# A change to a kernel

A Trainium2 kernel in raw Bass for eight cores. Each change is traced through the code before it is run; then its result is given, and at the end why.

## The inputs

From the reference program:

~~~python
D_MODEL = 1024
BATCH = 8
SEQ = 2048
DEPTH = 1
DEC_BATCH = 16
DEC_SEQ = 16
PAST_LEN = 4096
CHUNK = 64
MIX_WIDTH = D_MODEL
RET_WIDTH = MIX_WIDTH // 2
HG_WIDTH = MIX_WIDTH - RET_WIDTH
RET_HEADS = 4
RET_DK = RET_WIDTH // RET_HEADS
RET_DV = RET_WIDTH // RET_HEADS
HG_HEADS = 4
HG_DK = HG_WIDTH // HG_HEADS
HG_DV = HG_WIDTH // HG_HEADS
IN_WIDTH = 4 * RET_WIDTH + 4 * HG_WIDTH
ROPE_THETA = 10000.0
EPS = 1e-6
kernel_name = "hybrid_retention_hgrn2_stream_step"
def setup_inputs(seed: int = 0) -> dict:
    key = jax.random.key(seed)
    ks = jax.random.split(key, 9)
    x_prompt = jax.random.normal(ks[0], (BATCH, SEQ, D_MODEL), jnp.float32)
    x_sample = jax.random.normal(ks[1], (DEC_BATCH, DEC_SEQ, D_MODEL), jnp.float32)
    state_ret = 0.5 * jax.random.normal(ks[2], (DEPTH, DEC_BATCH, RET_HEADS, RET_DK, RET_DV), jnp.float32)
    state_hgrn = 0.3 * jax.random.normal(ks[3], (DEPTH, DEC_BATCH, HG_HEADS, HG_DK, HG_DV), jnp.float32)
    w_in = jax.random.normal(ks[4], (DEPTH, D_MODEL, IN_WIDTH), jnp.float32) * D_MODEL ** -0.5
    w_out = jax.random.normal(ks[5], (DEPTH, MIX_WIDTH, D_MODEL), jnp.float32) * MIX_WIDTH ** -0.5
    g_pre = 1.0 + 0.05 * jax.random.normal(ks[6], (DEPTH, D_MODEL), jnp.float32)
    g_post = 1.0 + 0.05 * jax.random.normal(ks[7], (DEPTH, D_MODEL), jnp.float32)
    lower_bounds = 0.1 * jax.random.normal(ks[8], (DEPTH + 1, HG_WIDTH), jnp.float32)
    return {"x_prompt": x_prompt, "x_sample": x_sample, "state_ret": state_ret, "state_hgrn": state_hgrn,
            "w_in": w_in, "w_out": w_out, "g_pre": g_pre, "g_post": g_post, "lower_bounds": lower_bounds}
~~~

## The kernel

This version passes the check below. Parts that the changes do not touch are left out, as marked.

~~~python
import sys
import numpy as np
from contextlib import ExitStack
import concourse.bass as bass
import concourse.mybir as mybir
from concourse.bass_utils import run_bass_kernel_spmd
F32 = mybir.dt.float32
BF16 = mybir.dt.bfloat16
ALU = mybir.AluOpType
AF = mybir.ActivationFunctionType
PE, ACT, DVE, POOL, SP = "pe", "act", "dve", "pool", "sp"
ENGS = (PE, ACT, DVE, POOL, SP)
D_MODEL = 1024
SEQ = 2048
DEC_SEQ = 16
PAST_LEN = 4096
EPS = 1e-6
N_CORES = 8
N_BANKS = 8
DMA_RATE = 310.0
DMA_RATE_0 = 230.0
HW_SHARE = 0.45
TR_SHARE = 0.08
class Bank:
    def __init__(self, reserve):
        self.reserve = reserve
        self.idx = 0
class Net:
    def __init__(self):
        self.t = 0.0
        self.queues = ([], [])
        self.coming = []
    def issue(self, t, soft, nbytes, op, tr):
        self.coming.append([max(t, self.t), 0 if soft else 1, float(nbytes), op, tr])
        self.coming.sort(key=lambda x: x[0])
# ... lines 36 to 68 left out
class Sched:
    def __init__(self):
        self.ops = []
        self.last_w = {}
        self.readers = {}
        self.jitter = None
    def op(self, eng, fn, reads=(), writes=(), dma_key=None, deps=()):
        oid = len(self.ops)
        d = set(deps)
        for b in reads:
            w = self.last_w.get(b)
            if w is not None:
                d.add(w)
        for b in writes:
            w = self.last_w.get(b)
            if w is not None:
                d.add(w)
            d.update(self.readers.get(b, ()))
        d.discard(oid)
        self.ops.append(dict(eng=eng, fn=fn, deps=d, dma_key=dma_key, sig=False, sem=None, val=0, line=sys._getframe(1).f_lineno,
                             writes=tuple(writes), banks=[b for b in dict.fromkeys(tuple(reads) + tuple(writes)) if isinstance(b, Bank)]))
        for b in reads:
            self.readers.setdefault(b, []).append(oid)
        for b in writes:
            self.last_w[b] = oid
            self.readers[b] = []
        return oid
    def estimate_costs(self):
        class _Ins:
            def then_inc(self, *a, **k):
                return self
        class _Fake:
            def __init__(self, eng):
                self.eng = eng
                self.cost = 0.0
                self.lat = 0.0
                self.port = False
                self.nbytes = 0
# ... lines 107 to 139 left out
                        nsb = sum(1 for a_ in ins_ if not a_.tensor.name.startswith("bank"))
                        if nsb == 2 or (nsb == 1 and len(ins_) == 1 and name in ("tensor_copy", "tensor_scalar") and
                                        ins_[0].dtype == F32 and not out.tensor.name.startswith("bank")):
# ... lines 143 to 177 left out
    def bank(self, reserve=0):
        v = Bank(reserve)
        return v
    def list_schedule(self):
# ... lines 182 to 204 left out
        for i, o in enumerate(ops):
            prio[i] += o.get("boost", 0.0)
        if self.jitter is not None:
            noise = np.random.RandomState(self.jitter[0]).uniform(-1.0, 1.0, n) * self.jitter[1]
            for i in range(n):
                prio[i] += float(noise[i])
        XLAT = 110.0
        WIN = 300.0
# ... lines 213 to 218 left out
        for i, o in enumerate(ops):
            if ndeps[i] == 0:
                avail[o["eng"]].append(i)
        free_t = {e: 900.0 for e in ENGS}
        cold, port_free = 0.0, 0.0
# ... lines 224 to 226 left out
        def free_bank(v):
            fr = [k for k in range(N_BANKS) if held[k] is None or left[held[k]] == 0]
            if len(fr) <= v.reserve:
                return None
            return min(fr, key=lambda k: (free_at[k], k))
        def landed(until):
            out = net.advance(until)
            for i, t in out:
                o = ops[i]
                t += o["lat"]
                o["t_land"] = t
                for sx in succ[i]:
                    ready_t[sx] = max(ready_t[sx], t + XLAT)
                    ndeps[sx] -= 1
                    if ndeps[sx] == 0:
                        avail[ops[sx]["eng"]].append(sx)
            return len(out)
        while done < n:
# ... lines 245 to 299 left out
            if o["port"]:
                port_free = fin + 40.0
            order[e].append(i)
            done += 1
            dlat = o["lat"]
# ... lines 305 to 313 left out
            for sx in succ[i]:
# ... lines 315 to 318 left out
                if ndeps[sx] == 0:
                    avail[ops[sx]["eng"]].append(sx)
        landed(1e9)
        self.est_makespan = max(max(free_t.values()), max(o.get("t_land", 0.0) for o in ops))
        return order
    def add_fillers(self, order, filler):
# ... lines 325 to 327 left out
        for i, o in enumerate(ops):
            for v in o["banks"]:
                users.setdefault(v, []).append(i)
        held = [None] * N_BANKS
        new = []
        prev_fin = ops[dep_op]["t_fin"] + 400.0
        nfill = [0]
        def put(cnt, deps, k):
            for _ in range(cnt):
                new.append(len(ops))
                ops.append(dict(eng=PE, fn=lambda e: fn(e, k), deps=deps, dma_key=None, sig=False, sem=None, val=0, line=0,
                                writes=(), banks=[], cost=fdur, lat=0.0, nbytes=0))
                nfill[0] += 1
        def done_at(d):
            return ops[d]["t_land"] if ops[d]["dma_key"] is not None else ops[d]["t_fin"]
        def idle_bank(t):
            best = None
            for k in range(N_BANKS):
                u = users[held[k]] if held[k] is not None else []
                f = max([done_at(d) for d in u], default=0.0)
                if f + 300.0 < t and (best is None or f < best[0]):
                    best = (f, k, u)
            return best
        for i in order[PE]:
            o = ops[i]
            gap = o["t_start"] - prev_fin
            if o["t_start"] < t_max:
                if gap > gap_min:
                    bk = idle_bank(prev_fin)
                    if bk is not None:
                        put(int((gap - margin) / fdur), {dep_op} | set(bk[2]), bk[1])
            elif gap > late_min:
                bk = idle_bank(prev_fin)
                if bk is not None:
                    chain = []
                    d = i
                    while True:
# ... lines 365 to 368 left out
                        if done_at(d) < prev_fin:
                            break
                        chain.append(d)
                    put(burst, {dep_op} | set(bk[2]), bk[1])
                    for d in reversed(chain[1:]):
                        put(burst, {dep_op, d} | set(bk[2]), bk[1])
            prev_fin = max(prev_fin, o["t_fin"])
            if o["allocs"] is not None:
                held[o["allocs"].idx] = o["allocs"]
            new.append(i)
        order[PE] = new
        self.n_fillers = nfill[0]
        return order
    def emit(self, nc, stack, reorder=True, filler=None):
# ... lines 383 to 402 left out
        esem = {e: stack.enter_context(nc.semaphore("sem_" + e)) for e in (PE, ACT, DVE, POOL)}
        dsem, dcount = {}, {}
        ecount = {e: 0 for e in ENGS}
        for i, o in enumerate(ops):
            if o["dma_key"] is not None:
                k = o["dma_key"]
                if k not in dsem:
                    dsem[k] = stack.enter_context(nc.semaphore("dsem%d" % len(dsem)))
# ... lines 411 to 440 left out
        def _(e):
            run(e, PE)
        @block.scalar
        def _(e):
            run(e, ACT)
        @block.vector
        def _(e):
            run(e, DVE)
        @block.gpsimd
        def _(e):
            run(e, POOL)
        @block.sync
        def _(e):
            run(e, SP)
def rsl(start, n):
    stop = start - n
    return slice(start, stop if stop >= 0 else None, -1)
def build_nc(limit=None, marks=None):
    nc = bass.Bass("TRN2", target_bir_lowering=False)
    def din(name, shape):
        return nc.dram_tensor(name, list(shape), F32, kind="ExternalInput").ap()
    def dout(name, shape):
        return nc.dram_tensor(name, list(shape), F32, kind="ExternalOutput").ap()
# ... lines 464 to 475 left out
    gl = din("gl", [128, 2, 4])
    yp = dout("yp", [SEQ, D_MODEL])
    ys = dout("ys", [2 * DEC_SEQ, D_MODEL])
    nrp = dout("nrp", [4, 128, 128])
    nhp = dout("nhp", [4, 128, 128])
    nrs = dout("nrs", [2, 4, 128, 128])
    nhs = dout("nhs", [2, 4, 128, 128])
    with ExitStack() as st:
        def sb(name, shape, dt):
            return st.enter_context(nc.sbuf_tensor(name, list(shape), dt))
        LS = 48
        NSLOT = 4
        CW = 129
        Wi = sb("Wi", [128, 8, 4096], BF16)
        Wo = sb("Wo", [128, 8, 1024], BF16)
        gpre = sb("gpre", [128, 1024], F32)
        gpost = sb("gpost", [128, 1024], F32)
        NROT, NQT, NQK = 3, 1, 3
        rot = [sb("rot%d" % i, [128, 192], F32) for i in range(NROT)]
# ... lines 495 to 502 left out
        xs = [sb("xs%d" % i, [128, 1024], F32) for i in range(2)]
        xr = [sb("xr%d" % i, [128, 1024], F32) for i in range(2)]
        xbf = [sb("xbf%d" % i, [128, 1024], BF16) for i in range(2)]
        mhalf = sb("mhalf", [128, 4], F32)
        ssx = sb("ssx", [128, 4], F32)
        rsx = sb("rsx", [128, 4], F32)
        xTs = [sb("xT%d" % i, [128, 8, 512], BF16) for i in range(2)]
        tA = [sb("tA%d" % i, [128, 512], F32) for i in range(2)]
        tB = [sb("tB%d" % i, [128, 512], F32) for i in range(2)]
        NF = 2
# ... lines 513 to 523 left out
        V = [sb("V%d" % i, [128, 1024], BF16) for i in range(NSLOT)]
        gate = [sb("gate%d" % i, [128, 1024], BF16) for i in range(NSLOT)]
        Kth = sb("Kth", [128, 512], BF16)
        AT = sb("AT", [128, 8, 128], BF16)
# ... lines 528 to 532 left out
        ogT = sb("ogT", [128, 8, 128], BF16)
        ss2 = sb("ss2", [128, 2], F32)
        rs2 = sb("rs2", [128, 1], F32)
        psum = [st.enter_context(nc.psum_tensor("bank%d" % i, [128, 512], F32)) for i in range(N_BANKS)]
        def pb(v):
            return psum[v.idx]
        def pbb(v):
            return psum[v.idx][:].bitcast(BF16)
        S = Sched()
        stores = []
        late_dma = []
        warm = sb("warm", [128, 1], F32)
        S.op(DVE, lambda e: e.memset(warm[:], 0.0), writes=["warm"])
        S.op(ACT, lambda e: e.activation(out=warm[:], in_=warm[:], func=AF.Tanh), reads=["warm"], writes=["warm"])
        S.op(POOL, lambda e: e.memset(ident[:], 1.0), writes=["ident"])
# ... lines 548 to 571 left out
        for i in range(NF):
            S.op(POOL, lambda e, i=i: e.memset(fG[i][:, :, CW - 1:CW], 1.0), writes=[("fG", i)])
        gid = S.op(SP, lambda e: e.dma_start(out=gpre[:], in_=g_pre), writes=["gpre"], dma_key="gpre")
        S.ops[gid]["boost"] = 19.5e6
        late_dma.append(S.op(SP, lambda e: e.dma_start(out=gpost[:], in_=g_post), writes=["gpost"], dma_key="gpost"))
        S.op(SP, lambda e: e.dma_start(out=tkT[:], in_=tk), writes=["tk"], dma_key="tk")
        S.op(SP, lambda e: e.dma_start(out=glT[:], in_=gl), writes=["glT"], dma_key="glT")
        S.op(SP, lambda e: e.dma_start(out=lbt[:], in_=lbs.rearrange("p (r h) -> p r h", r=2)), writes=["lbt"], dma_key="lbt")
        LBC = ["lbc0", "lbc1"]
        class Blk:
            pass
        def prompt_block(b):
            k = Blk()
            k.b, k.par, k.L, k.rows, k.nt, k.nch, k.cw, k.cl, k.ti, k.ns = b, b % 2, 128, 128, 512, 4, CW, 128, 0, 4
            k.xT = xTs[k.par]
            k.QT, k.KT = QTh[k.par], KTh[k.par]
            k.sample = False
            return k
        def sample_block():
            k = Blk()
            k.b, k.par, k.L, k.rows, k.nt, k.nch, k.cw, k.cl, k.ti, k.ns = 4, 0, 16, LS, LS, 2, 17, 16, 1, 1
            k.xT = xTs[0]
            k.QT, k.KT = QTh[0], KTh[0]
            k.sample = True
            return k
        nA = [0]
        first_norms = []
        def stage_A(k, j):
            i = nA[0]
            nA[0] += 1
            slot = i % 2
            L = k.rows
            xbuf, xkey = xs[slot], ("xs", slot)
            if i in (2, 3):
                xbuf, xkey = xr[slot], ("xr", slot)
            if k.sample:
                S.op(POOL, lambda e: e.memset(xbuf[0:LS, :], 0.0), writes=[xkey])
                S.op(SP, lambda e: e.dma_start(out=xbuf[0:16, :], in_=xsm[0:16, :]), writes=[xkey], dma_key=("xsm", 0))
                S.op(SP, lambda e: e.dma_start(out=xbuf[32:48, :], in_=xsm[16:32, :]), writes=[xkey], dma_key=("xsm", 1))
            else:
                t0 = (k.b * 4 + j) * 128
                xid = S.op(SP, lambda e: e.dma_start(out=xbuf[:], in_=xp[t0:t0 + 128, :]), writes=[xkey], dma_key=xkey)
                if i < 4:
                    S.ops[xid]["boost"] = 20e6 - 1e6 * i
                elif i < 6:
                    S.ops[xid]["deps"].add(S.last_w[('Wi', 5, 3)])
            n0 = len(S.ops)
            junk, jk = (xbf[slot], [("xbf", slot)]) if i >= 4 else (gate[i], [("gate", i, 0), ("gate", i, 512)])
            sq = i % 4
            S.op(ACT, lambda e: e.activation(out=junk[0:L, :], in_=xbuf[0:L, :], func=AF.Square, scale=1.0 / 32,
# ... lines 622 to 626 left out
            S.op(POOL, lambda e: e.tensor_tensor(out=rsx[0:L, sq:sq + 1], in0=ssx[0:L, sq:sq + 1],
                                                 in1=mhalf[0:L, 0:1], op=ALU.pow),
                 reads=[("ssx", sq), "mhalf"], writes=[("rsx", sq)])
            S.op(DVE, lambda e: e.scalar_tensor_tensor(out=xbf[slot][0:L, :], in0=xbuf[0:L, :], scalar=rsx[0:L, sq:sq + 1],
                                                       in1=gpre[0:L, :], op0=ALU.mult, op1=ALU.mult),
                 reads=[xkey, ("rsx", sq), "gpre"], writes=[("xbf", slot)])
            if i == 3:
                first_norms.append(len(S.ops) - 1)
            if (k.b >= 2 and not k.sample):
                S.op(SP, lambda e: e.dma_start_transpose(out=k.xT[:, :, j * 128:(j + 1) * 128], in_=xbf[slot][:, :]),
                     reads=[("xbf", slot)], writes=[("xT", k.par, j)], dma_key=("xtr", slot))
            else:
                T = S.bank()
                def tr(e):
                    ins = None
                    for kc in range(8):
                        ins = e.transpose(out=pbb(T)[:, kc * L:(kc + 1) * L], in_=xbf[slot][0:L, kc * 128:(kc + 1) * 128],
                                          identity=ident[0:L, 0:L])
                    return ins
                S.op(PE, tr, reads=[("xbf", slot), "ident"], writes=[T, ("xT", k.par, j)])
                S.op(ACT, lambda e: e.activation(out=k.xT[:, :, j * 128:j * 128 + L],
                                                 in_=pbb(T)[:, 0:8 * L].rearrange("p (k l) -> p k l", k=8), func=AF.Copy),
# ... lines 649 to 652 left out
        def WK(seg, q0=0, q1=4, nm="Wi"):
            return [(nm, seg, q) for q in range(q0, q1)]
        def proj_fm(k, col0, seg, claim):
            v = S.bank(reserve=RESP)
            nt = k.nt
            def mm(e):
                ins = None
                for kc in range(8):
                    ins = e.matmul(pb(v)[:, 0:nt], lhsT=Wi[:, kc, col0:col0 + 128], rhs=k.xT[:, kc, 0:nt],
                                   start=(kc == 0), stop=(kc == 7))
                return ins
            S.op(PE, mm, reads=WK(seg) + [("xT", k.par, j) for j in range(k.ns)], writes=[v] + claim)
            return v
        def proj_tm(k, j, seg, claim):
            v = S.bank(reserve=RESP)
            L = k.rows
            parts = 4 if (not k.sample and k.b == 0 and seg < 2) else 1
            for q in range(parts):
                k0, k1 = q * 8 // parts, (q + 1) * 8 // parts
                def mm(e, k0=k0, k1=k1):
                    ins = None
                    for kc in range(k0, k1):
                        ins = e.matmul(pb(v)[0:L, :], lhsT=k.xT[:, kc, j * 128:j * 128 + L], rhs=Wi[:, kc, seg * 512:(seg + 1) * 512],
                                       start=(kc == 0), stop=(kc == 7))
                    return ins
                S.op(PE, mm, reads=WK(seg, k0 // 2, k1 // 2) + [("xT", k.par, j)], writes=[v] + (claim if q == 0 else []))
            return v
        def lb_chain():
            S.op(DVE, lambda e: e.tensor_tensor(out=lbd[:], in0=lbt[:, 0, :], in1=lbt[:, 1, :], op=ALU.subtract),
                 reads=["lbt"], writes=["lbd"], deps=first_norms)
            S.op(ACT, lambda e: e.activation(out=lbd[:], in_=lbd[:], func=AF.Tanh, scale=0.5), reads=["lbd"], writes=["lbd"])
            S.op(DVE, lambda e: e.tensor_scalar(out=lbc[:, 0, :], in0=lbd[:], scalar1=0.25, scalar2=0.75, op0=ALU.mult, op1=ALU.add),
                 reads=["lbd"], writes=["lbc0"])
            S.op(DVE, lambda e: e.tensor_scalar(out=lbc[:, 1, :], in0=lbd[:], scalar1=-0.25, scalar2=0.25, op0=ALU.mult, op1=ALU.add),
                 reads=["lbd"], writes=["lbc1"])
        def set_ret_dec(k):
            for c in range(k.nch):
                S.op(DVE, lambda e, c=c: e.tensor_copy(out=decSs[k.par][:, c, 0:4], in_=glT[:, k.ti, :]),
                     reads=["glT"], writes=[("decS", k.par, c, h) for h in range(4)], deps=first_norms)
        nB = [0]
        def stage_B_hg(k, h):
            f = nB[0] % NF
            nB[0] += 1
            cl, nch, step = k.cl, k.nch, (1 if not k.sample else 2)
            G, R, SQ, IV = fG[f], fR[f], fQ, inv[f]
            def tok(t):
                return t[:, 0:k.nt].rearrange("p (c l) -> p c l", l=cl)[:, ::step, :]
            def pack(t):
                return t[:, 0:nch * cl].rearrange("p (c l) -> p c l", l=cl)
            v = proj_fm(k, 5 * 512 + h * 128, 5, [("fF", f)])
            S.op(ACT, lambda e: e.activation(out=pb(v)[:, 0:k.nt], in_=pb(v)[:, 0:k.nt], func=AF.Tanh, scale=0.5),
                 reads=[v], writes=[v])
            S.op(ACT, lambda e: e.activation(out=pb(v)[:, 0:k.nt], in_=pb(v)[:, 0:k.nt], func=AF.Identity, scale=lbc[:, 1, h:h + 1],
                                             bias=lbc[:, 0, h:h + 1]),
                 reads=[v] + LBC, writes=[v])
            st_ = cl * step
            for c in range(nch):
                S.op(DVE, lambda e, c=c: e.tensor_tensor_scan(out=G[:, c, rsl(cl - 1, cl)], data0=pb(v)[:, rsl(c * st_ + cl - 1, cl)], data1=zer[:, 0:cl],
                                                              initial=1.0, op0=ALU.mult, op1=ALU.add),
                     reads=[v, "zer"], writes=[("fG", f)] if c == 0 else [("fG", f, c)])
            gk = [("fG", f)] + [("fG", f, c) for c in range(1, nch)]
            S.op(DVE, lambda e: e.reciprocal(out=IV[:, 0:nch].unsqueeze(2), in_=G[:, 0:nch, 0:1]),
                 reads=gk, writes=[("inv", f)])
            S.op(ACT, lambda e: e.activation(out=decSs[k.par][:, 0:nch, 4 + h:5 + h], in_=G[:, 0:nch, 0:1], func=AF.Copy),
                 reads=gk, writes=[("decS", k.par, c, 4 + h) for c in range(nch)])
            S.op(POOL, lambda e: e.tensor_tensor(out=(tok(k.KT[:, 0, h, :]) if k.sample else k.KT[:, :, h, :]), in0=G[:, 0:nch, 1:cl + 1],
                                                 in1=G[:, 0:nch, 0:cl], op=ALU.subtract),
                 reads=gk, writes=[("KT", k.par, h)])
            for c in range(nch):
                S.op(DVE, lambda e, c=c: e.tensor_tensor_scan(out=pack(R)[:, c, :], data0=pb(v)[:, c * st_:c * st_ + cl], data1=zer[:, 0:cl],
                                                              initial=IV[:, c:c + 1], op0=ALU.mult, op1=ALU.add),
                     reads=[v, "zer", ("inv", f), ("fF", f)], writes=[("fR", f)] if c == 0 else [("fR", f, c)])
            v2 = proj_fm(k, 4 * 512 + h * 128, 4, ["fQ"])
            S.op(ACT, lambda e: e.activation(out=pack(SQ), in_=tok(pb(v2)), func=AF.Silu),
                 reads=[v2], writes=["fQ"])
            S.op(POOL, lambda e: e.tensor_tensor(out=tok(k.QT[:, h, :]), in0=pack(SQ), in1=pack(R), op=ALU.mult),
                 reads=["fQ", ("fR", f)] + [("fR", f, c) for c in range(1, nch)], writes=[("QT", k.par, h)])
        nT = [0]
        def stage_B_ret(k, j, sl, sq, rs_):
            L = k.rows
            T = S.bank()
            dsts = []
            for which in (0, 1):
                ts = nT[0] % 2
                nT[0] += 1
                v = proj_tm(k, j, which, [("tA", ts), ("tB", ts)] if k.sample or k.b else ["first"])
                cosb = rot[rs_][0:L, 0:64].unsqueeze(1).to_broadcast([L, 8, 64])
                sinb = rot[rs_][0:L, 64:192].rearrange("p (t d) -> p t d", t=2).unsqueeze(1).to_broadcast([L, 4, 2, 64])
                S.op(DVE, lambda e, v=v, ts=ts, cosb=cosb: e.tensor_tensor(out=tA[ts][0:L, :].rearrange("p (a d) -> p a d", d=64),
                                                                           in0=pb(v)[0:L, :].rearrange("p (a d) -> p a d", d=64),
                                                                           in1=cosb, op=ALU.mult),
                     reads=[v, ("rot", rs_)], writes=[("tA", ts)])
                S.op(DVE, lambda e, v=v, ts=ts, sinb=sinb: e.tensor_tensor(out=tB[ts][0:L, :].rearrange("p (h t d) -> p h t d", t=2, d=64),
                                                                           in0=pb(v)[0:L, :].rearrange("p (h t d) -> p h t d", t=2, d=64)[:, :, ::-1, :],
                                                                           in1=sinb, op=ALU.mult),
                     reads=[v, ("rot", rs_)], writes=[("tB", ts)])
# ... lines 749 to 751 left out
                else:
                    dst, dk = Ktr[sl], ("Ktr", sl)
                S.op(POOL, lambda e, ts=ts, dst=dst: e.tensor_tensor(out=dst[0:L, :], in0=tA[ts][0:L, :], in1=tB[ts][0:L, :], op=ALU.add),
                     reads=[("tA", ts), ("tB", ts)], writes=[dk])
                dsts.append((dst, dk))
            if (k.b >= 1 and not k.sample):
                for w_, (dst, dk) in enumerate(dsts):
                    S.op(SP, lambda e, w_=w_, dst=dst: e.dma_start_transpose(out=QKr[sq][:, w_ * 4:w_ * 4 + 4, :], in_=dst[:, :]),
                         reads=[dk], writes=[("QKr", sq, w_)], dma_key=("qtr", sq, w_))
            else:
                def tr(e):
                    ins = None
                    for w_, (dst, dk) in enumerate(dsts):
                        for h in range(4):
                            o = (w_ * 4 + h) * L
                            ins = e.transpose(out=pbb(T)[:, o:o + L], in_=dst[0:L, h * 128:(h + 1) * 128], identity=ident[0:L, 0:L])
                    return ins
# ... lines 769 to 771 left out
        def stage_C(k, j, sl):
            L = k.rows
            for seg, kind, off in ((2, "v", 0), (6, "v", 512), (3, "g", 0), (7, "g", 512)):
                v = proj_tm(k, j, seg, [("V" if kind == "v" else "gate", sl, off)])
                if seg == 2:
                    vd = tkT[0:L, k.ti, 0:4].unsqueeze(2).to_broadcast([L, 4, 128])
                    S.op(DVE, lambda e, v=v, vd=vd: e.tensor_tensor(out=V[sl][0:L, 0:512].rearrange("p (h e) -> p h e", h=4),
                                                                    in0=pb(v)[0:L, :].rearrange("p (h e) -> p h e", h=4),
                                                                    in1=vd, op=ALU.mult),
                         reads=[v, "tk"], writes=[("V", sl, 0)])
                elif kind == "v":
                    S.op(ACT, lambda e, v=v, off=off: e.activation(out=V[sl][0:L, off:off + 512], in_=pb(v)[0:L, :], func=AF.Copy),
                         reads=[v], writes=[("V", sl, off)])
                else:
                    S.op(ACT, lambda e, v=v, off=off: e.activation(out=gate[sl][0:L, off:off + 512], in_=pb(v)[0:L, :], func=AF.Silu),
                         reads=[v], writes=[("gate", sl, off)])
        nD = [0]
        sc0 = [None]
        def stage_D(k, j, sl, sq, states, fresh):
            L = k.rows
# ... lines 792 to 794 left out
            cs = slice(j * 128, j * 128 + L)
            mask = maskS if k.sample else maskT
            for g in range(2):
                hs = range(g * 4, g * 4 + 4)
# ... lines 799 to 809 left out
                for c, (p0, Sst, Sb, kS, kSb) in enumerate(states):
                    if fresh:
                        continue
                    cc = c if k.sample else j
                    S.op(POOL, lambda e, Sst=Sst, cc=cc, g=g, gsl=gsl: e.tensor_tensor(
                        out=Sst[:, gsl].rearrange("p (h e) -> p h e", h=4), in0=Sst[:, gsl].rearrange("p (h e) -> p h e", h=4),
# ... lines 816 to 820 left out
                def sc(e, hs=hs, Kf=Kf, Qf=Qf, vsc=vsc):
                    ins = None
                    for q_, h in enumerate(hs):
                        ins = e.matmul(pb(vsc)[0:L, q_ * L:(q_ + 1) * L], lhsT=Kf(h), rhs=Qf(h), start=True, stop=True)
                    return ins
                scid = S.op(PE, sc, reads=qkk, writes=[vsc, ("AT", g)])
                if g == 0:
# ... lines 828 to 830 left out
                    del late_dma[:]
                S.op(DVE, lambda e, g=g, vsc=vsc: e.tensor_tensor(out=AT[0:L, g * 4:(g + 1) * 4, 0:L],
                                                                  in0=pb(vsc)[0:L, 0:4 * L].rearrange("p (h t) -> p h t", h=4),
                                                                  in1=mask[0:L, 0:L].unsqueeze(1).to_broadcast([L, 4, L]), op=ALU.mult),
                     reads=[vsc, "maskT", "maskS"], writes=[("AT", g)])
                if g == 1:
                    if (k.b >= 1 and not k.sample):
                        S.op(SP, lambda e: e.dma_start_transpose(out=Kth[:, :].rearrange("p (h d) -> p h d", h=4), in_=k.KT[:, j, :, :].rearrange("p h s -> p (h s)")),
                             reads=[("KT", par, h) for h in range(4)], writes=["Kth"], dma_key="ktr")
                    else:
                        T = S.bank()
                        def ktr(e, hs=hs, T=T):
                            ins = None
                            for q_, h in enumerate(hs):
                                ins = e.transpose(out=pbb(T)[0:L, q_ * 128:(q_ + 1) * 128], in_=Kf(h), identity=ident[:])
                            return ins
# ... lines 847 to 850 left out
                def omm(e, hs=hs, vo=vo, Qf=Qf):
                    ins = None
                    for q_, h in enumerate(hs):
                        ins = e.matmul(pb(vo)[0:L, q_ * 128:(q_ + 1) * 128], lhsT=AT[0:L, h, 0:L], rhs=V[sl][0:L, h * 128:(h + 1) * 128],
                                       start=True, stop=fresh)
                        if not fresh:
                            for (p0, Sst, Sb, kS, kSb) in states:
                                cl = k.cl
                                ins = e.matmul(pb(vo)[p0:p0 + cl, q_ * 128:(q_ + 1) * 128], lhsT=Qf(h)[:, p0:p0 + cl],
                                               rhs=Sb[:, h * 128:(h + 1) * 128], start=False, stop=True)
                    return ins
                S.op(PE, omm, reads=[("AT", g), ("V", sl, g * 512)] + [(s[4], g) for s in states] + qkk, writes=[vo] + [("og", vs, h) for h in hs])
                gsl = slice(g * 512, (g + 1) * 512)
                for (p0, Sst, Sb, kS, kSb) in states:
                    vd = S.bank()
                    def dsm(e, hs=hs, vd=vd, p0=p0, Kt=Kt):
                        ins = None
                        p1 = p0 + k.cl
                        for q_, h in enumerate(hs):
                            ins = e.matmul(pb(vd)[:, q_ * 128:(q_ + 1) * 128], lhsT=Kt[p0:p1, q_ * 128:(q_ + 1) * 128],
                                           rhs=V[sl][p0:p1, h * 128:(h + 1) * 128], start=True, stop=True)
                        return ins
                    S.op(PE, dsm, reads=[kkt, ("V", sl, g * 512)], writes=[vd])
                    if not fresh:
                        S.op(DVE, lambda e, vd=vd, Sst=Sst, gsl=gsl: e.tensor_tensor(out=Sst[:, gsl], in0=pb(vd)[:, :], in1=Sst[:, gsl], op=ALU.add),
                             reads=[vd, kS[g], (kSb, g)], writes=[kS[g]])
                    else:
                        S.op(DVE, lambda e, vd=vd, Sst=Sst, gsl=gsl: e.tensor_copy(out=Sst[:, gsl], in_=pb(vd)[:, :]),
                             reads=[vd], writes=[kS[g]])
                for q_, h in enumerate(hs):
                    S.op(ACT, lambda e, q_=q_, h=h, vo=vo: e.activation(out=ogs[vs][0:L, h * 128:(h + 1) * 128], in_=pb(vo)[0:L, q_ * 128:(q_ + 1) * 128],
                                                                        func=AF.Square, scale=128.0 ** -0.5, accum_out=ssq[vs][0:L, h:h + 1]),
                         reads=[vo], writes=[("ssq", vs, h), ("og", vs, h)])
# ... lines 884 to 889 left out
                for q_, h in enumerate(hs):
                    S.op(DVE, lambda e, q_=q_, h=h, vo=vo: e.scalar_tensor_tensor(out=ogs[vs][0:L, h * 128:(h + 1) * 128],
                                                                                 in0=pb(vo)[0:L, q_ * 128:(q_ + 1) * 128],
                                                                                 scalar=rsq[vs][0:L, h:h + 1],
                                                                                 in1=gate[sl][0:L, h * 128:(h + 1) * 128],
                                                                                 op0=ALU.mult, op1=ALU.mult),
                         reads=[vo, ("rsq", vs, g), ("gate", sl, g * 512)], writes=[("og", vs, h)])
            return vs
        def stage_E(k, j, vs):
            L = k.rows
            og = ogs[vs]
            slot = vs
            acc = not k.sample and not (k.b == 3 and j == 3)
            t0 = (k.b * 4 + j) * 128
            if k.sample:
                S.op(POOL, lambda e: e.memset(xr[slot][0:LS, :], 0.0), writes=[("xr", slot)])
                S.op(SP, lambda e: e.dma_start(out=xr[slot][0:16, :], in_=xsm[0:16, :]), writes=[("xr", slot)], dma_key=("xrm", 0), deps=[sc0[0]])
                S.op(SP, lambda e: e.dma_start(out=xr[slot][32:48, :], in_=xsm[16:32, :]), writes=[("xr", slot)], dma_key=("xrm", 1), deps=[sc0[0]])
            elif not acc:
                t0 = (k.b * 4 + j) * 128
                S.op(SP, lambda e: e.dma_start(out=xr[slot][:], in_=xp[t0:t0 + 128, :]), writes=[("xr", slot)], dma_key=("xr", slot),
                     deps=[sc0[0]] + ([S.last_w[("Wi", 7, 3)]] if k.b == 0 else []))
            if (k.b >= 1 and not k.sample and not (k.b == 3 and j == 3)):
                S.op(SP, lambda e: e.dma_start_transpose(out=ogT[:, :, :], in_=og[:, :]), reads=[("og", vs, h) for h in range(8)],
                     writes=["ogT"], dma_key="otr")
            else:
                T = S.bank()
                def tr(e):
                    ins = None
                    for kc in range(8):
                        ins = e.transpose(out=pbb(T)[:, kc * L:(kc + 1) * L], in_=og[0:L, kc * 128:(kc + 1) * 128], identity=ident[0:L, 0:L])
                    return ins
                S.op(PE, tr, reads=[("og", vs, h) for h in range(8)] + ["ident"], writes=[T, "ogT"])
                S.op(ACT, lambda e: e.activation(out=ogT[:, :, 0:L], in_=pbb(T)[:, 0:8 * L].rearrange("p (k l) -> p k l", k=8), func=AF.Copy),
                     reads=[T], writes=["ogT"])
            ybk = []
            for n in range(2):
                y = S.bank(reserve=RESY)
                ybk.append(y)
                def mm(e, n=n, y=y):
                    ins = None
                    for kc in range(8):
                        ins = e.matmul(pb(y)[0:L, :], lhsT=ogT[:, kc, 0:L], rhs=Wo[:, kc, n * 512:(n + 1) * 512],
                                       start=(kc == 0), stop=(kc == 7))
                    return ins
                S.op(PE, mm, reads=["ogT"] + WK(n, nm="Wo"), writes=[y])
                S.op(ACT, lambda e, n=n, y=y: e.activation(out=og[0:L, n * 512:(n + 1) * 512], in_=pb(y)[0:L, :], func=AF.Square, scale=1.0 / 32,
                                                           accum_out=ss2[0:L, n:n + 1]),
                     reads=[y], writes=[("ss2", n)] + [("og", vs, n * 4 + r) for r in range(4)])
                if not acc:
                    S.op(DVE, lambda e, n=n, y=y: e.tensor_tensor(out=pb(y)[0:L, :], in0=pb(y)[0:L, :],
                                                                  in1=gpost[0:L, n * 512:(n + 1) * 512], op=ALU.mult),
                         reads=[y, "gpost", ("ss2", n)], writes=[y])
            S.op(POOL, lambda e: e.tensor_scalar(out=rs2[0:L, :], in0=ss2[0:L, 0:1], scalar1=ss2[0:L, 1:2], scalar2=EPS,
                                                op0=ALU.add, op1=ALU.add), reads=[("ss2", 0), ("ss2", 1)], writes=["rs2"])
            S.op(POOL, lambda e: e.tensor_tensor(out=rs2[0:L, :], in0=rs2[0:L, :], in1=mhalf[0:L, 0:1], op=ALU.pow),
                 reads=["rs2", "mhalf"], writes=["rs2"])
            if acc:
                for n in range(2):
                    S.op(DVE, lambda e, n=n: e.scalar_tensor_tensor(out=xr[slot][0:L, n * 512:(n + 1) * 512], in0=pb(ybk[n])[0:L, :],
                                                                    scalar=rs2[0:L, 0:1], in1=gpost[0:L, n * 512:(n + 1) * 512],
                                                                    op0=ALU.mult, op1=ALU.mult),
                         reads=[ybk[n], "rs2", "gpost"], writes=[("xr", slot) if n == 0 else ("xr1", slot)])
                S.op(POOL, lambda e: e.dma_start(out=xr[slot][:], in_=xp[t0:t0 + 128, :], accum_op=ALU.add),
                     reads=[("xr1", slot)], writes=[("xr", slot)], dma_key=("xacc", slot))
            else:
                for n in range(2):
                    S.op(DVE, lambda e, n=n: e.scalar_tensor_tensor(out=xr[slot][0:L, n * 512:(n + 1) * 512], in0=pb(ybk[n])[0:L, :],
                                                                    scalar=rs2[0:L, 0:1], in1=xr[slot][0:L, n * 512:(n + 1) * 512],
                                                                    op0=ALU.mult, op1=ALU.add),
                         reads=[ybk[n], "rs2", ("xr", slot), ("xr1", slot)], writes=[("xr", slot), ("xr1", slot)])
            if k.sample:
                stores.append(S.op(SP, lambda e: e.dma_start(out=ys[0:16, :], in_=xr[slot][0:16, :]), reads=[("xr", slot), ("xr1", slot)], dma_key=("sts", 0)))
                stores.append(S.op(SP, lambda e: e.dma_start(out=ys[16:32, :], in_=xr[slot][32:48, :]), reads=[("xr", slot), ("xr1", slot)], dma_key=("sts", 1)))
            else:
                stores.append(S.op(SP, lambda e: e.dma_start(out=yp[t0:t0 + 128, :], in_=xr[slot][:]), reads=[("xr", slot), ("xr1", slot)], dma_key=("st", slot)))
        def store_state(dst_r, dst_h, tag, Sbuf, kS):
            for dst, g, nm in ((dst_r, 0, "r"), (dst_h, 1, "h")):
                stores.append(S.op(SP, lambda e, dst=dst, g=g: e.dma_start(out=dst.rearrange("h d e -> d h e"),
                                                                           in_=Sbuf[:, g * 512:(g + 1) * 512].rearrange("p (h e) -> p h e", h=4)),
                                   reads=[kS[g]], dma_key=("sst", tag, nm)))
        RESP, RESY = 3, 1
        blocks = [prompt_block(b) for b in range(4)]
        smp = sample_block()
        ntile = [0]
        def rot_load(rs_, t0):
            rid = S.op(SP, lambda e: e.dma_start(out=rot[rs_][:], in_=rot_p[t0:t0 + 128, :]), writes=[("rot", rs_)], dma_key=("rot", rs_))
            return rid
        def front(k):
            for j in range(k.ns):
                stage_A(k, j)
            if k.b == 0:
                lb_chain()
            if k.sample or k.b < 2:
                set_ret_dec(k)
            if k.sample:
                for i in range(NF):
                    S.op(POOL, lambda e, i=i: e.memset(fG[i][:, 0:2, 16:17], 1.0), writes=[("fG", i)] + [("fG", i, c) for c in range(1, 4)])
                S.op(POOL, lambda e: e.memset(k.QT[:, :, 0:LS], 0.0), writes=[("QT", k.par, h) for h in range(4)])
                S.op(POOL, lambda e: e.memset(k.KT[:, 0, :, 0:LS], 0.0), writes=[("KT", k.par, h) for h in range(4)])
            for h in range(4):
                stage_B_hg(k, h)
        def tile(k, j):
            n = ntile[0]
            ntile[0] += 1
            sl, sq, rs_ = n % NSLOT, n % NQK, n % NROT
            if k.sample:
                S.op(POOL, lambda e: e.memset(rot[rs_][0:LS, :], 0.0), writes=[("rot", rs_)])
                for p0 in (0, 32):
                    S.op(SP, lambda e, p0=p0: e.dma_start(out=rot[rs_][p0:p0 + 16, :], in_=rot_s), writes=[("rot", rs_)], dma_key=("rots", p0))
            else:
                rot_load(rs_, (k.b * 4 + j) * 128)
            stage_B_ret(k, j, sl, sq, rs_)
            stage_C(k, j, sl)
            if k.sample:
                states = []
                for c in range(2):
                    for src, g, nm in ((sret, 0, "r"), (shg, 1, "h")):
                        S.op(SP, lambda e, src=src, g=g, c=c: e.dma_start(out=xs[c][:, g * 512:(g + 1) * 512].rearrange("p (h e) -> p h e", h=4),
                                                                          in_=src[c].rearrange("h d e -> d h e")),
                             reads=[("xs", c)], writes=[("xsS", c, g)], dma_key=("sld", nm, c), deps=S.readers.get(("xs", c), ()))
                    states.append((32 * c, xs[c], xbf[c], (("xsS", c, 0), ("xsS", c, 1)), ("xbf", c)))
            else:
                states = [(0, Sst_p, Sb_p, ("S0", "S1"), "Sb")]
            vs = stage_D(k, j, sl, sq, states, (not k.sample) and k.b == 0 and j == 0)
            if k.sample:
                for c in range(2):
                    store_state(nrs[c], nhs[c], ("s", c), xs[c], states[c][3])
            elif k.b == 3 and j == 3:
                store_state(nrp, nhp, "p", Sst_p, ("S0", "S1"))
            stage_E(k, j, vs)
        for b in range(4):
            front(blocks[b])
            if b == 3:
                for j in range(4):
                    if j == 4:
                        front(smp)
                        tile(smp, 0)
                    tile(blocks[b], j)
                if 4 == 4:
                    front(smp)
                    tile(smp, 0)
            else:
                for j in range(4):
                    tile(blocks[b], j)
        S.op(SP, lambda e: e.nop(), deps=stores)
        def filler_fn(e, k):
            return e.matmul(psum[k][:, 0:128], lhsT=ident[:], rhs=ident[:], start=True, stop=True)
        S.jitter = (3, 500.0)
        S.emit(nc, st, filler=(filler_fn, ident_ready, 700.0, 400.0, 60.0, 16000.0, 1300.0, 6))
    return nc
def _host_tables():
    d = 128
    inv = (1.0 / (np.float32(10000.0) ** (np.arange(0, d, 2, dtype=np.float32) / np.float32(d)))).astype(np.float32)
    def rot(pos):
        ang = (pos.astype(np.float32)[:, None] * inv[None, :]).astype(np.float32)
        c = np.cos(ang).astype(np.float32)
        s = np.sin(ang).astype(np.float32)
        return np.ascontiguousarray(np.concatenate([c, -s, s], axis=1)).astype(np.float32)
    rot_p = rot(np.arange(SEQ, dtype=np.float32))
    rot_s = rot(PAST_LEN + np.arange(DEC_SEQ, dtype=np.float32))
    lg = np.log((1.0 - 2.0 ** (-5.0 - np.arange(4, dtype=np.float32))).astype(np.float32)).astype(np.float64)
    def tok(L):
        t = np.arange(L, dtype=np.float64)
        vdec = np.exp(lg[None, :] * (L - 1.0 - t[:, None])) * (128.0 ** -0.5)
        eps = EPS * np.exp(2.0 * lg[None, :] * (L - 1.0 - t[:, None]))
        return np.concatenate([vdec, eps, np.full((L, 4), EPS)], axis=1)
    tk = np.zeros((128, 2, 12), dtype=np.float64)
    tk[:, 0, :] = tok(128)
    tk[:, 1, 4:] = EPS
    for s0 in (0, 32):
        tk[s0:s0 + 16, 1, :] = tok(16)
    glv = np.stack([np.exp(lg * 128.0), np.exp(lg * 16.0)], axis=0).astype(np.float32)
    gl = np.ascontiguousarray(np.broadcast_to(glv[None], (128, 2, 4))).astype(np.float32)
    return dict(rot_p=rot_p, rot_s=rot_s, tk=tk.astype(np.float32), gl=gl)
_NC_CACHE = {}
def kernel(x_prompt, x_sample, state_ret, state_hgrn, w_in, w_out, g_pre, g_post, lower_bounds):
    f32 = lambda a: np.ascontiguousarray(np.asarray(a, dtype=np.float32))
    x_prompt, x_sample = f32(x_prompt), f32(x_sample)
    state_ret, state_hgrn = f32(state_ret), f32(state_hgrn)
    w_in, w_out, g_pre, g_post, lower_bounds = f32(w_in), f32(w_out), f32(g_pre), f32(g_post), f32(lower_bounds)
    if "nc" not in _NC_CACHE:
        _NC_CACHE["nc"] = build_nc()
        _NC_CACHE["tabs"] = _host_tables()
    nc = _NC_CACHE["nc"]
    tabs = _NC_CACHE["tabs"]
    in_maps = []
    for c in range(N_CORES):
        m = dict(tabs)
        m["xp"] = x_prompt[c]
        m["xsm"] = np.ascontiguousarray(x_sample[2 * c:2 * c + 2].reshape(2 * DEC_SEQ, D_MODEL))
        m["sret"] = np.ascontiguousarray(state_ret[0, 2 * c:2 * c + 2])
        m["shg"] = np.ascontiguousarray(state_hgrn[0, 2 * c:2 * c + 2])
        m["w_in"] = w_in[0]
# ... lines 1084 to 1086 left out
        m["lbs"] = np.ascontiguousarray(lower_bounds.reshape(2, 4, 128).transpose(2, 0, 1)).reshape(128, 8)
        in_maps.append(m)
    res = run_bass_kernel_spmd(nc, in_maps, core_ids=list(range(N_CORES)))
    r = res.results
    y_p = np.stack([r[c]["yp"] for c in range(N_CORES)], axis=0)
    y_s = np.concatenate([r[c]["ys"].reshape(2, DEC_SEQ, D_MODEL) for c in range(N_CORES)], axis=0)
    nrp = np.stack([r[c]["nrp"] for c in range(N_CORES)], axis=0)[None]
    nrs = np.concatenate([r[c]["nrs"] for c in range(N_CORES)], axis=0)[None]
# ... lines 1095 to 1099 left out
~~~

## The check

Each version is built for the chip and then run in the instruction-level simulator with its race detector on. The run must end, and the outputs must be finite and agree with the reference within bounds. A version can fail by a data race, a semaphore race, a deadlock, NaN or inf, wrong values, a read of memory that it has not written, or a refusal by the build. The simulator fills memory that was never written with NaN and refuses most reads of bytes that still belong to an earlier tile.

## Change 1, to the kernel above

~~~diff
--- before.py
+++ after.py
@@ -937,9 +937,10 @@
                                                            accum_out=ss2[0:L, n:n + 1]),
                      reads=[y], writes=[("ss2", n)] + [("og", vs, n * 4 + r) for r in range(4)])
                 if not acc:
-                    S.op(DVE, lambda e, n=n, y=y: e.tensor_tensor(out=pb(y)[0:L, :], in0=pb(y)[0:L, :],
+                    yk, yd = ([("tA", n)] if k.sample else [y]), [("ss2", n)]
+                    S.op(DVE, lambda e, n=n, y=y: e.tensor_tensor(out=tA[n][0:L, :] if k.sample else pb(y)[0:L, :], in0=pb(y)[0:L, :],
                                                                   in1=gpost[0:L, n * 512:(n + 1) * 512], op=ALU.mult),
-                         reads=[y, "gpost", ("ss2", n)], writes=[y])
+                         reads=[y, "gpost"] + yd, writes=yk)
             S.op(POOL, lambda e: e.tensor_scalar(out=rs2[0:L, :], in0=ss2[0:L, 0:1], scalar1=ss2[0:L, 1:2], scalar2=EPS,
                                                 op0=ALU.add, op1=ALU.add), reads=[("ss2", 0), ("ss2", 1)], writes=["rs2"])
             S.op(POOL, lambda e: e.tensor_tensor(out=rs2[0:L, :], in0=rs2[0:L, :], in1=mhalf[0:L, 0:1], op=ALU.pow),
@@ -954,13 +955,18 @@
                      reads=[("xr1", slot)], writes=[("xr", slot)], dma_key=("xacc", slot))
             else:
                 for n in range(2):
-                    S.op(DVE, lambda e, n=n: e.scalar_tensor_tensor(out=xr[slot][0:L, n * 512:(n + 1) * 512], in0=pb(ybk[n])[0:L, :],
+                    S.op(DVE, lambda e, n=n: e.scalar_tensor_tensor(out=xr[slot][0:L, n * 512:(n + 1) * 512],
+                                                                    in0=tA[n][0:L, :] if k.sample else pb(ybk[n])[0:L, :],
                                                                     scalar=rs2[0:L, 0:1], in1=xr[slot][0:L, n * 512:(n + 1) * 512],
                                                                     op0=ALU.mult, op1=ALU.add),
-                         reads=[ybk[n], "rs2", ("xr", slot), ("xr1", slot)], writes=[("xr", slot), ("xr1", slot)])
+                         reads=[("tA", n) if k.sample else ybk[n], "rs2", ("xr", slot), ("xr1", slot)], writes=[("xro", slot, n)])
             if k.sample:
-                stores.append(S.op(SP, lambda e: e.dma_start(out=ys[0:16, :], in_=xr[slot][0:16, :]), reads=[("xr", slot), ("xr1", slot)], dma_key=("sts", 0)))
-                stores.append(S.op(SP, lambda e: e.dma_start(out=ys[16:32, :], in_=xr[slot][32:48, :]), reads=[("xr", slot), ("xr1", slot)], dma_key=("sts", 1)))
+                stores.append(S.op(SP, lambda e: e.dma_start(out=ys[0:16, :], in_=xr[slot][0:16, :]), reads=[("xr", slot), ("xro", slot, 0), ("xro", slot, 1)], dma_key=("sts", 0)))
+                stores.append(S.op(SP, lambda e: e.dma_start(out=ys[16:32, :], in_=xr[slot][32:48, :]), reads=[("xr", slot), ("xro", slot, 0), ("xro", slot, 1)], dma_key=("sts", 1)))
+            elif not acc:
+                for n in range(2):
+                    stores.append(S.op(SP, lambda e, n=n: e.dma_start(out=yp[t0:t0 + 128, n * 512:(n + 1) * 512], in_=xr[slot][:, n * 512:(n + 1) * 512]),
+                                       reads=[("xr", slot), ("xro", slot, n)], dma_key=("sth", n)))
             else:
                 stores.append(S.op(SP, lambda e: e.dma_start(out=yp[t0:t0 + 128, :], in_=xr[slot][:]), reads=[("xr", slot), ("xr1", slot)], dma_key=("st", slot)))
         def store_state(dst_r, dst_h, tag, Sbuf, kS):
@@ -1035,7 +1041,7 @@
         S.op(SP, lambda e: e.nop(), deps=stores)
         def filler_fn(e, k):
             return e.matmul(psum[k][:, 0:128], lhsT=ident[:], rhs=ident[:], start=True, stop=True)
-        S.jitter = (3, 500.0)
+        S.jitter = (13, 500.0)
         S.emit(nc, st, filler=(filler_fn, ident_ready, 700.0, 400.0, 60.0, 16000.0, 1300.0, 6))
     return nc
 def _host_tables():
~~~

### Trace

1. The diff, hunk by hunk.
- Hunk 1, stage_E, `if not acc`: for the sample block the gpost multiply writes SBUF `tA[n]` under key `("tA", n)` instead of bank `y`. Reads stay `y`, `gpost`, `("ss2", n)`.
- Hunk 2a: the residual scalar_tensor_tensor takes in0 from `tA[n]` for the sample. Its writes change from `("xr", slot), ("xr1", slot)` to `("xro", slot, n)`.
- Hunk 2b: the sample stores read `("xr", slot)` and both `xro` keys. The non-acc prompt tile gets two half stores with dma keys `("sth", 0)`, `("sth", 1)`.
- Hunk 3: jitter seed 3 becomes 13, so engine orders and bank assignment change.

2. Which calls take the changed path? `acc = not k.sample and not (k.b == 3 and j == 3)`. Tiles n = 0..14 are acc and unchanged. Tile n = 15 (b=3, j=3, L=128, t0=1920) and the sample tile n = 16 (L=48) are non-acc, traced in that order. `slot = vs`, and `vs` is set in left-out lines of stage_D. `xr` has two buffers, so slot is 0 or 1; both cases are checked below.

3. Who last touched `tA[n]` before the new write? stage_B_ret takes `ts = nT[0] % 2` twice per tile. The sample has nT = 32, 33, so ts = 0, 1. DVE writes `("tA", ts)` and POOL reads `reads=[("tA", ts), ("tB", ts)]`. The new op has `writes=[("tA", n)]`, so `Sched.op` adds `last_w` (the DVE rotary op) and `readers` (the POOL add) to its deps. The sample tile is the last traced, so no later printed op writes `tA`. No hazard remains on these buffers.

4. Shapes and operands of hunk 1. `tA[n]` is [128, 512] F32; `tA[n][0:48, :]` matches `pb(y)[0:48, :]` and `gpost[0:48, n*512:(n+1)*512]`. One input is PSUM, one SBUF, the output is F32 in SBUF. Rows 0:48 of `y` are all written by `mm`, with `lhsT=ogT[:, kc, 0:L]`. `yk` is a list consumed at once by `S.op`, and `k` is fixed per call, so late binding changes nothing.

5. Can ACT and DVE now meet on bank `y`? Before, DVE wrote `y`, which ordered it after the ACT Square as a reader. Now for the sample both only read `y`. The Trainium skill, PSUM — Partial Sum Buffer, states that two engines on one bank and quadrant collide even read against read. The Square has `writes=[("ss2", n)] + ...` and the DVE op reads `yd = [("ss2", n)]`, so DVE depends on the Square directly. That read-after-write edge keeps them apart.

6. Bank lifetime. `banks` collects Bank keys from reads and writes. For sample `y` the users are now `mm`, the Square and the gpost multiply; the residual op no longer names or touches the bank. Release therefore comes earlier and still after the last real access. The release edges for a reused bank lie in left-out lines of list_schedule and emit; fillers take `set(bk[2])`, all users of the held bank, as deps. For n = 15 `yk = [y]` and in0 is still `pb(ybk[n])` with `ybk[n]` in reads, the same key set as before.

7. Residual op, sample: in0 `tA[n][0:48]`, scalar `rs2[0:48, 0:1]`, in1 `xr[slot][0:48, half n]`. All three are SBUF and start at partition 0. The Trainium skill, VectorE: DVE Perf Modes, says the back end refuses such an instruction and a hang can arise when SBUF inputs start at different partitions or quadrants; here they coincide. Its DVE neighbour, the gpost multiply, is ordered by the key `("tA", n)`. `estimate_costs` now counts two SBUF inputs, which affects a cost flag in partly left-out lines.

8. Is `xr` loaded before the residual reads it? For n = 15 the SP load writes `("xr", slot)` and the op reads that key. For the sample, the memset, load `("xrm", 0)` and load `("xrm", 1)` all write `("xr", slot)`, so they are chained by write-after-write deps, and the residual depends on the last one. Rows 16:32 come from the memset, so all 48 rows are written.

9. The two residual ops no longer depend on each other. n=0 touches columns 0:512 and n=1 columns 512:1024, for both read and write. The bytes are disjoint, so no order is needed.

10. Stores. For n = 15, store n reads `xr[slot][:, n*512:(n+1)*512]` with `("xro", slot, n)`, whose last writer is residual op n. Store 0 may overlap residual op 1, but on the other 2 KiB of each partition. DRAM targets are `yp[1920:2048, 0:512]` and `yp[1920:2048, 512:1024]`: disjoint, together the full tile. The sample stores read whole rows and list both `xro` keys, so both halves are final. All are appended to `stores`, which the closing nop depends on.

11. Write-after-read on `xr` under the new key name: does an earlier reader escape? Earlier acc store of the slot reads `("xr", slot)`; the load or memset of step 8 writes that key, so it follows the store's completion, and the residual follows the load. If the sample shared the slot with n = 15, its memset writes `("xr", slot)`, whose readers list holds both residual ops and both half stores of n = 15, so it comes after all four. If it uses the other slot, the readers list holds the store of the last acc tile there. The dropped write of `("xr1", slot)` matters only to later ops using that key; after n = 15 only the sample residual reads it, and no acc tile follows.

12. Semaphores. `dsem` creates one per dma_key; `("sth", 0)` and `("sth", 1)` add two, each used by one DMA, so no count is shared between transfers in flight. `("st", slot)` loses one use. The total cannot be formed because weight-load keys are left out, and growth of two is small. SBUF use is unchanged.

13. Values. Sample: tA = y·gpost in F32, then tA·rs2 + x, the same arithmetic as through PSUM. `ss2` is taken from the raw `y` by the Square. For n = 15 the in-place multiply still follows the Square.

14. Cycles and the new seed. New edges run from earlier traced ops to later ones, so the graph stays acyclic. The seed only perturbs `prio`; order comes from list_schedule over the same deps, and waits come from emit, both partly left out. A missing dependency elsewhere could surface under another order, but the printed lines show none created by this diff.

15. Weighing. No certain fault was found. The riskiest new access is the sample's DVE read of bank `y` beside the ACT Square, closed by `reads=[y, "gpost"] + yd` with `yd = [("ss2", n)]`; next is the half store beside the other residual op, closed by disjoint columns. What remains possible is a race exposed by seed 13 in unprinted scheduling code. The forecast is a pass.

Verdict before the run: it passes the check (chance of passing: 85 in 100).

### Result

The version passed the check. It also gave the right result on a Trainium2 chip.

## Why change 1 passed

A near version failed with a data race:

~~~text
PsumBankConflict: PSUM bank conflict (core 0): Activation READ(bank1) and the earlier DVE READ(bank1) both use PSUM bank 1, partitions 0-31, and nothing orders them: the earlier instruction is DVE instruction #520 and engine Activation is only synchronized with DVE instructions through #516.
Prior Instruction I-4470 : DVE TensorTensor out=[dt.float32@tA0_set:[[512, 48], [1, 512]]] in=[dt.float32@bank1_set:[[512, 48], [1, 512]], dt.float32@gpost_set:[[1024, 48], [1, 512]]] op=AluOpType.mult  update:S[sem_dve]++1
[cut]
~~~

From that version to this one:

~~~diff
--- before.py
+++ after.py
@@ -938,5 +938,5 @@
                      reads=[y], writes=[("ss2", n)] + [("og", vs, n * 4 + r) for r in range(4)])
                 if not acc:
-                    yk, yd = ([("tA", n)], []) if k.sample else ([y], [("ss2", n)])
+                    yk, yd = ([("tA", n)] if k.sample else [y]), [("ss2", n)]
                     S.op(DVE, lambda e, n=n, y=y: e.tensor_tensor(out=tA[n][0:L, :] if k.sample else pb(y)[0:L, :], in0=pb(y)[0:L, :],
                                                                   in1=gpost[0:L, n * 512:(n + 1) * 512], op=ALU.mult),
~~~

The change turns the sample's gpost multiply from a writer of bank `y` into a reader: it now writes `tA[n]`. `Sched.op` adds deps from `last_w` for reads and from `readers` only for writes, so two readers of one key get no edge. The ACT Square also has only `reads=[y]`. What orders the pair is `yd = [("ss2", n)]` in `reads=[y, "gpost"] + yd`, since the Square writes `("ss2", n)`.

The near version set `yd` to `[]` for the sample, so on bank `y` both ops had only their edge to `mm`, and none to each other. Its message names that DVE op: I-4470, out `tA0_set`, inputs `bank1_set` and `gpost_set`, 48 rows, so n = 0 of the sample. It is DVE instruction #520, while Activation was synchronized only through #516. The Activation instruction is not printed; it is likely the Square with `accum_out=ss2[0:L, n:n + 1]`.

The rule comes from the Trainium skill, PSUM — Partial Sum Buffer: two engines on one bank and quadrant at once collide, read against read included, and readers mostly get wrong data. The message agrees, naming partitions 0-31. The near version on a chip is not run. In the original kernel the same pair was protected twice, by `writes=[y]` and by the `("ss2", n)` read.

The trace in hindsight. Step 5 decided it: it saw both engines become readers of `y` and closed the risk with `yd = [("ss2", n)]`, the edge the near version lacks. Recounted: t0 = 15·128 = 1920, sample nT = 32, 33 after 16 tiles of two, half row 512·4 = 2 KiB. Steps 2, 6, 12 and 14 rested on left-out lines (`vs`, bank release, semaphore total, emit), and step 3's "no later printed op" leaves those lines open too. The result settles these for this build: the two `sth` semaphores fit, and seed 13 exposed no race.

To carry over. When a change redirects an in-place PSUM op to SBUF under a scheduler that orders only on writes, list every other engine that reads that bank and find the explicit edge, or the chain of edges, between the readers, since read against read on one bank and quadrant collides.
